# A change to a kernel

A Trainium2 kernel in raw Bass. Each change is traced through the code before it is run; then its result is given, and at the end why.

## The inputs

From the reference program:

~~~python
D_MODEL = 1024
BATCH = 1
SEQ = 512
DEPTH = 2
HEAD_DIM = 64
GROUP_HEADS = 4
GROUP_WIDTH = GROUP_HEADS * HEAD_DIM
N_MIXERS = 4
MIX_WIDTH = N_MIXERS * GROUP_WIDTH
DIFF_HALF = HEAD_DIM // 2
MLSTM_CHUNK = 64
MLSTM_CONV = 4
HGRN_KEY = 64
HGRN_CHUNK = 16
NSA_KV_DIM = HEAD_DIM
CMP_LEN = 32
CMP_STRIDE = 16
SEL_BLOCK = 64
SEL_TOPK = 16
WINDOW = 512
Q_BLOCK = 128
N_GROUPS = 4
EXPERTS_PER_GROUP = 8
TOPK_IN_GROUP = 2
D_EXPERT = 256
EPS = 1e-6
NEG_INF = -1e30
LB_FLOOR = 1e-30
F32 = jnp.float32
IN_WIDTHS = (
    GROUP_WIDTH, GROUP_WIDTH, GROUP_WIDTH,
    GROUP_WIDTH, GROUP_WIDTH, GROUP_WIDTH, GROUP_HEADS, GROUP_HEADS, GROUP_WIDTH,
    GROUP_HEADS * HGRN_KEY, GROUP_HEADS * HGRN_KEY, GROUP_WIDTH, GROUP_WIDTH,
    GROUP_WIDTH, 6 * NSA_KV_DIM, 3 * GROUP_HEADS,
)
IN_COLS = sum(IN_WIDTHS)
kernel_name = "hymba_style_diffattn_mlstm_hgrn2_nsa_hmoe"
~~~

The reference program's inputs, by name, type and shape:

~~~text
x: float32 [1, 512, 1024]
norm_mix: float32 [2, 1024]
norm_ffn: float32 [2, 1024]
w_in: float32 [2, 1024, 3476]
w_out: float32 [2, 1024, 1024]
diff_q_gain: float32 [2, 32]
diff_k_gain: float32 [2, 32]
diff_lambda: float32 [2, 4, 32]
diff_sub_gain: float32 [2, 4, 64]
mlstm_conv: float32 [2, 4, 512]
mlstm_gate_bias: float32 [2, 2, 4]
mlstm_out_gain: float32 [2, 4, 64]
hgrn_lower_bounds: float32 [2, 256]
hgrn_out_gain: float32 [2, 4, 64]
nsa_cmp_pos: float32 [2, 2, 32, 64]
nsa_cmp_w1: float32 [2, 2, 2048, 64]
nsa_cmp_w2: float32 [2, 2, 64, 64]
nsa_q_gain: float32 [2, 64]
nsa_k_gain: float32 [2, 3, 64]
nsa_out_gain: float32 [2, 4, 64]
moe_w_group: float32 [2, 1024, 4]
moe_b_group: float32 [2, 4]
moe_w_expert: float32 [2, 1024, 32]
moe_b_expert: float32 [2, 32]
moe_w_gate: float32 [2, 4, 8, 1024, 256]
moe_w_up: float32 [2, 4, 8, 1024, 256]
moe_w_down: float32 [2, 4, 8, 256, 1024]
~~~

## The kernel

This version passes the check below. Parts that the changes do not touch are left out, as marked.

~~~python
import math
from contextlib import ExitStack
import numpy as np
import concourse.bass as bass
from concourse import mybir
F32 = mybir.dt.float32
I32 = mybir.dt.int32
ALU = mybir.AluOpType
ACT = mybir.ActivationFunctionType
AX = mybir.AxisListType
LAYERS, SEQ, DIM = 2, 512, 1024
P = 128
NC = SEQ // P
KD = DIM // P
HEADS, HD = 4, 64
GW = HEADS * HD
HALF = HD // 2
IN_COLS = 3476
EPS = 1e-6
NEG = -1e30
CMP_LEN, CMP_STRIDE = 32, 16
NCMP = (SEQ - CMP_LEN) // CMP_STRIDE + 1
EXPERTS, GROUPS, PER_GROUP, FF = 32, 4, 8, 256
HB = 32
NB = SEQ // HB
LEVELS = 5
LN_SPLIT = 2.0 ** 50
AQ, AK, AV, BV, BI, BF, BO, CI, CG, DQ, KS, VS, KW, VW, DG, PW = (
    0, 256, 512, 768, 1024, 1028, 1032, 1288, 1544, 1800, 2056, 2120, 2184, 2248, 2312, 2324)
W_IN = [(0, 512), (2824, 384), (3208, 268), (512, 256), (768, 512), (1800, 512), (1280, 260), (1540, 260),
        (2312, 512)]
PROJ = [
# ... lines 33 to 42 left out
LOADS = len(W_IN) + 2
R_DQ, R_DK, R_NQ, R_NK, R_OG, R_BG, R_BE, R_LAM, RW = 0, 32, 64, 128, 320, 1344, 1348, 1380, 1508
C_NM, C_NF, C_CONV, C_POS, C_LB, C_GB, CW = 0, 8, 16, 32, 64, 68, 70
K_ID, K_LVL, K_CAUS, K_CMPB, K_CMPV, K_SEG, K_IOTA, KW_ALL = (
    0, 128, 896, 1024, 1520, 1644, 2156, 2164)
MAPS = []
# ... lines 49 to 54 left out
ITERS = [(m, c) for m in range(len(MAPS)) for c in range(NC)]
ST = 1200
MOE_UNROLL = 2
MOE_TILES = 12 * MOE_UNROLL
MOE_TURNS = EXPERTS // MOE_UNROLL
WOFF = [0, 512, 896, 1152]
ROOTS = 5
# ... lines 62 to 71 left out
def psum_plan():
    at, n = {}, 0
    def add(key):
        nonlocal n
        at[key] = n
        n += 1
    for l in range(LAYERS):
# ... lines 79 to 100 left out
        for kind, i in attention_order():
# ... lines 102 to 129 left out
        at[(l, "moe")] = n
        n += MOE_TILES * MOE_TURNS
    return at
class Steps:
    def __init__(self, eng, own):
        self.eng, self.own, self.n = eng, own, {}
    def count(self, ins, sem):
        ins.then_inc(sem, 1)
        self.n[id(sem)] = self.n.get(id(sem), 0) + 1
        return self.n[id(sem)]
    def then(self, ins, sem=None):
        sem = self.own if sem is None else sem
        self.eng.wait_ge(sem, self.count(ins, sem))
def build(nc, d, out):
    ctx = ExitStack()
    with ctx:
        def sb(name, shape, dt=F32):
            return ctx.enter_context(nc.sbuf_tensor(name, shape, dt))
        def sem(name):
            return ctx.enter_context(nc.semaphore(name))
        X = sb("X", [P, NC, DIM])
        hT = sb("hT", [P, KD, SEQ])
        K = sb("K", [P, KW_ALL])
        R = sb("R", [P, RW])
        C = sb("C", [P, CW])
        M = sb("area", [P, 39008])
        st = sb("stats", [P, ST])
        def area(a, shape):
            n = int(np.prod(shape))
            v = M[:, a:a + n]
            if len(shape) == 2:
                v = v.rearrange("p (a b) -> p a b", a=shape[0])
            if len(shape) == 3:
                v = v.rearrange("p (a b c) -> p a b c", a=shape[0], b=shape[1])
            return v
        tok = area(0, [NC, DIM])
        Pn = area(4096, [NC, PW])
        wring = area(13392, [2, KD, 512])
        bias = area(21584, [8, 512])
        QKT = area(25680, [8, SEQ])
# ... lines 170 to 181 left out
        WT = area(25680, [2, 1280])
        D = area(28240, [2, SEQ])
        E = area(35932, [2, SEQ])
# ... lines 185 to 191 left out
        A = area(31836, [HEADS, SEQ])
        St = area(21584, [2, 16, P])
        ering = area(0, [2, 6144])
        h2n = area(24576, [NC, DIM])
        actT = area(28672, [2, 2, SEQ])
        sil = area(30720, [2, SEQ])
        wr = area(31744, [KD, 36])
        rt = area(32100, [NC, 36])
        ident = K[:, K_ID:K_ID + P]
        caus = K[:, K_CAUS:K_CAUS + P]
        psum = [ctx.enter_context(nc.psum_tensor(f"bank{i}", [P, 512], F32)) for i in range(8)]
        at = psum_plan()
        at_st = [0]
        def small(*shape):
            n = int(np.prod(shape))
            v = st[:, at_st[0]:at_st[0] + n]
            at_st[0] += n
            if len(shape) == 2:
                v = v.rearrange("p (a b) -> p a b", a=shape[0])
            if len(shape) == 3:
                v = v.rearrange("p (a b c) -> p a b c", a=shape[0], b=shape[1])
            return v
# ... lines 214 to 223 left out
        rbest, rsecond, rmark, gprob, rx1 = (small(NC) for _ in range(5))
        ghot, rx0 = small(NC, GROUPS), small(NC, GROUPS)
        hot1, hot2, l8 = (small(NC, PER_GROUP) for _ in range(3))
        rx = (rx0, rx1)
        gate = small(NC, GROUPS, PER_GROUP)
        assert at_st[0] <= ST
        names = """h2_ready const_in x_in par_in w1_in bias_in wr_in out_done
# ... lines 231 to 234 left out
        full = [sem(f"bank_full{i}") for i in range(8)]
        free = [sem(f"bank_free{i}") for i in range(8)]
        w_in_sem = [sem(f"w_in{i}") for i in range(2)]
        e_in = [sem(f"expert_in{i}") for i in range(MOE_UNROLL)]
        def take(eng, key):
            n = at[key]
            if n >= 8:
                eng.wait_ge(free[n % 8], n // 8)
            return psum[n % 8]
        def filled(ins, key):
            ins.then_inc(full[at[key] % 8], 1)
        def ready(eng, key):
            n = at[key]
            eng.wait_ge(full[n % 8], n // 8 + 1)
            return psum[n % 8]
        def release(ins, key):
            ins.then_inc(free[at[key] % 8], 1)
        def copied(eng, key):
            n = at[key]
            eng.wait_ge(free[n % 8], n // 8 + 1)
        def experts_done(eng, l):
            n = at[(l, "moe")] + MOE_TILES - 1
            eng.wait_ge(free[n % 8], n // 8 + 1 + MOE_TILES // 8 * (MOE_TURNS - 1))
        def x_ready(eng, l):
            if l:
                experts_done(eng, l - 1)
            else:
                eng.wait_ge(s["x_in"], 16)
        PTILES = []
        for g, parts in enumerate(PROJ):
            for kind, a, n, what in parts:
                for c in range(NC if kind == "n" else 1):
                    PTILES.append((g, kind, a, n, what, c, what == "kv" or len(PTILES) % 2 == 1))
        def ptile(l, g, kind, what, c):
            return (l, "pn", g, c) if kind == "n" else (l, "pt", what)
        LAST_OF = {g: ptile(0, *[(t[0], t[1], t[4], t[5]) for t in PTILES if t[0] == g][-1])[1:]
# ... lines 271 to 275 left out
        block = ctx.enter_context(nc.Block())
        @block.sync
        def _(sp):
            sp.dma_start(X[:, :, :], d["x"].rearrange("(c p) n -> p c n", p=P)).then_inc(s["x_in"], 16)
            sp.dma_start(K[:, :], d["constants"]).then_inc(s["const_in"], 16)
            def load_expert(l, e, u):
                for n, name in enumerate(("moe_w_gate", "moe_w_up")):
                    sp.dma_start(ering[:, u, 2048 * n:2048 * n + 2048].rearrange("p (k f) -> p k f", k=KD),
                                 d[name][l, bass.ds(e, 1)].rearrange("e (k p) f -> p (e k) f", p=P)) \
                        .then_inc(e_in[u], 16)
                sp.dma_start(ering[:, u, 4096:6144].rearrange("p (k f) -> p k f", k=2),
                             d["moe_w_down"][l, bass.ds(e, 1)].rearrange("e (k p) f -> p (e k) f", p=P)) \
                    .then_inc(e_in[u], 16)
            for l in range(LAYERS):
                if l:
                    experts_done(sp, l - 1)
                sp.dma_start(R[:, :], d["rows"][l:l + 1, :].to_broadcast([P, RW])).then_inc(s["par_in"], 16)
                sp.dma_start(C[:, :], d["columns"][l]).then_inc(s["par_in"], 16)
                for n in range(LOADS):
                    j = l * LOADS + n
                    if n >= 2:
                        ready(sp, (l,) + LAST_OF[n - 2])
                    if n < len(W_IN):
                        a, w = W_IN[n]
                        src = d["w_in"][l, :, a:a + w].rearrange("(k p) n -> p k n", p=P)
                    else:
                        w = 512
                        a = 512 * (n - len(W_IN))
                        src = d["w_out"][l, :, a:a + w].rearrange("(k p) n -> p k n", p=P)
                    sp.dma_start(wring[:, j % 2, :, 0:w], src).then_inc(w_in_sem[j % 2], 16)
                    if n == 1:
                        for i in range(2):
                            sp.dma_start(w1[:, i], d["nsa_cmp_w1"][l, i].rearrange("(j p) m -> p j m", p=P)) \
                                .then_inc(s["w1_in"], 16)
                        sp.dma_start(w2[0:HD, :, :], d["nsa_cmp_w2"][l].rearrange("j k m -> k j m")) \
                            .then_inc(s["w1_in"], 16)
                        sp.dma_start(bias[:, :, :], d["alibi"].rearrange("p (n m) -> p n m", n=8)) \
                            .then_inc(s["bias_in"], 16)
                copied(sp, (l, "wo", NC - 1, 1))
                sp.dma_start(wr[:, :, 0:GROUPS], d["moe_w_group"][l].rearrange("(k p) n -> p k n", p=P)) \
                    .then_inc(s["wr_in"], 16)
                sp.dma_start(wr[:, :, GROUPS:], d["moe_w_expert"][l].rearrange("(k p) n -> p k n", p=P)) \
                    .then_inc(s["wr_in"], 16)
                base = at[(l, "moe")]
                for u in range(MOE_UNROLL):
                    load_expert(l, u, u)
                with sp.Fori(0, MOE_TURNS - 1) as turn:
                    for u in range(MOE_UNROLL):
                        n = base + 12 * u + 11
                        sp.wait_ge(full[n % 8], turn * (MOE_TILES // 8) + n // 8 + 1)
                        load_expert(l, turn * MOE_UNROLL + MOE_UNROLL + u, u)
            experts_done(sp, LAYERS - 1)
            sp.dma_start(out.rearrange("(c p) n -> p c n", p=P), X[:, :, :]).then_inc(s["out_done"], 16)
            sp.wait_ge(s["out_done"], 16)
        @block.tensor
        def _(pe):
            def to_channels(l, name, src):
                for k in range(KD):
                    t = take(pe, (l, name, k))
# ... lines 335 to 337 left out
            def loaded(j):
                pe.wait_ge(w_in_sem[j % 2], 16 * (j // 2 + 1))
# ... lines 340 to 496 left out
            def experts(l):
                base = at[(l, "moe")]
                per = MOE_TILES // 8
                with pe.Fori(0, MOE_TURNS) as turn:
                    for u in range(MOE_UNROLL):
                        w = ering[:, u, :]
                        pe.wait_ge(e_in[u], turn * 48 + 48 * (l * MOE_TURNS + 1))
                        for j in range(4):
                            n = base + 12 * u + j
                            pe.wait_ge(free[n % 8], turn * per + n // 8)
                            t = psum[n % 8]
                            fh, gu = j // 2, j % 2
                            for k in range(KD):
                                a = 2048 * gu + FF * k + P * fh
                                last = pe.matmul(t[:, :], w[:, a:a + P], hT[:, k, :],
                                                 start=(k == 0), stop=(k == KD - 1))
                            last.then_inc(full[n % 8], 1)
                        for j in (1, 3):
                            n = base + 12 * u + j
                            pe.wait_ge(free[n % 8], turn * per + n // 8 + 1)
                        for j in range(8):
                            n = base + 12 * u + 4 + j
                            pe.wait_ge(free[n % 8], turn * per + n // 8)
                            t = psum[n % 8]
                            c, dh = j // 2, j % 2
                            for k in range(2):
                                last = pe.matmul(t[:, :], actT[:, u, k, c * P:(c + 1) * P],
                                                 w[:, 4096 + 1024 * k + 512 * dh:4096 + 1024 * k + 512 * dh + 512],
                                                 start=(k == 0), stop=(k == 1))
                            last.then_inc(full[n % 8], 1)
            pe.wait_ge(s["const_in"], 16)
            for l in range(LAYERS):
                pe.wait_ge(s["h_ready"], l + 1)
# ... lines 530 to 559 left out
                for k in range(KD):
                    copied(pe, (l, "h2", k))
                pe.wait_ge(s["wr_in"], 32 * (l + 1))
                t = take(pe, (l, "rt"))
                for c in range(NC):
# ... lines 565 to 568 left out
                experts(l)
        @block.scalar
        def _(act):
# ... lines 572 to 575 left out
            def root(l, u, a):
                act.wait_ge(s["mean"], ROOTS * l + u + 1)
                act.activation(a, a, ACT.Sqrt).then_inc(s["root"], 1)
            def evens(l, name, col):
                for k in range(0, KD, 2):
                    t = ready(act, (l, name, k))
# ... lines 582 to 586 left out
            act.wait_ge(s["const_in"], 16)
            for l in range(LAYERS):
                x_ready(act, l)
                squares(l, tok)
                root(l, 0, ms[:, 0:NC])
                act.wait_ge(s["par_in"], 32 * (l + 1))
                evens(l, "ht", C_NM)
                for g, kind, a, n, what, c, vector in PTILES:
# ... lines 595 to 682 left out
                base = at[(l, "moe")]
                per = MOE_TILES // 8
                with act.Fori(0, MOE_TURNS) as turn:
                    for u in range(MOE_UNROLL):
                        for fh in range(2):
                            n = base + 12 * u + 2 * fh
                            p = n + 1 - 12
                            act.wait_ge(free[p % 8], turn * per + p // 8 + 1)
                            act.wait_ge(full[n % 8], turn * per + n // 8 + 1)
                            act.activation(sil[:, fh, :], psum[n % 8][:, :], ACT.Silu).then_inc(free[n % 8], 1)
        @block.vector
        def _(dve):
# ... lines 695 to 714 left out
            def mul(o, a, c):
                return dve.tensor_tensor(o, a, c, ALU.mult)
# ... lines 717 to 1013 left out
            def route(l):
                t = ready(dve, (l, "rt"))
                release(dve.tensor_tensor(rt[:, :, :], t[:, 0:36 * NC].rearrange("p (c n) -> p c n", c=NC),
                                          R[:, R_BG:R_BG + 36].rearrange("p (o n) -> p o n", o=1)
                                          .to_broadcast([P, NC, 36]), ALU.add), (l, "rt"))
                copied(dve, (l, "rt"))
                desc = K[:, K_IOTA:K_IOTA + PER_GROUP].rearrange("p (o n) -> p o n", o=1)
                def col(v, n):
                    return v.rearrange("p (c o) -> p c o", o=1).to_broadcast([P, NC, n])
                def first_best(v, n, best, hot):
                    then(dve.tensor_reduce(best, v, AX.X, ALU.max))
                    then(dve.tensor_tensor(hot, v, col(best, n), ALU.is_equal))
                    then(mul(hot, hot, desc[:, :, PER_GROUP - n:].to_broadcast([P, NC, n])))
                    then(dve.tensor_reduce(rmark, hot, AX.X, ALU.max))
                    then(dve.tensor_tensor(hot, hot, col(rmark, n), ALU.is_equal))
                first_best(rt[:, :, 0:GROUPS], GROUPS, rbest, ghot)
                dve.tensor_tensor(rx[0], rt[:, :, 0:GROUPS], col(rbest, GROUPS), ALU.subtract).then_inc(s["rt_x"], 1)
                dve.wait_ge(s["rt_e"], 2 * l + 1)
                then(dve.tensor_reduce(gprob, rx[0], AX.X, ALU.add))
                then(dve.reciprocal(gprob, gprob))
                gh4 = ghot.rearrange("p c (g o) -> p c g o", o=1).to_broadcast([P, NC, GROUPS, PER_GROUP])
                then(mul(gate[:, :, :, :], rt[:, :, GROUPS:].rearrange("p c (g e) -> p c g e", g=GROUPS), gh4))
                then(dve.tensor_reduce(l8, gate[:, :, :, :].rearrange("p c g e -> p c e g"), AX.X, ALU.add))
                first_best(l8, PER_GROUP, rbest, hot1)
                then(dve.scalar_tensor_tensor(l8, hot1, -3e38, l8, ALU.mult, ALU.add))
                first_best(l8, PER_GROUP, rsecond, hot2)
                dve.tensor_tensor(rx[1], rsecond, rbest, ALU.subtract).then_inc(s["rt_x"], 1)
                dve.wait_ge(s["rt_e"], 2 * l + 2)
                then(dve.tensor_scalar(rbest, rx[1], 1.0, None, ALU.add))
                then(dve.reciprocal(rbest, rbest))
                then(mul(gprob, gprob, rbest))
                then(mul(rx[1], rx[1], gprob))
                then(mul(hot1, hot1, col(gprob, PER_GROUP)))
                then(mul(hot2, hot2, col(rx[1], PER_GROUP)))
                then(dve.tensor_tensor(hot1, hot1, hot2, ALU.add))
                h4 = hot1.rearrange("p c (o e) -> p c o e", o=1).to_broadcast([P, NC, GROUPS, PER_GROUP])
                then(mul(gate[:, :, :, :], h4, gh4))
            def experts(l):
                base = at[(l, "moe")]
                per = MOE_TILES // 8
                G = gate[:, :, :, :].rearrange("p c g e -> p c (g e)")
                with dve.Fori(0, MOE_TURNS) as turn:
                    for u in range(MOE_UNROLL):
                        for fh in range(2):
                            n = base + 12 * u + 2 * fh
                            dve.wait_ge(free[n % 8], turn * per + n // 8 + 1)
                            dve.wait_ge(full[(n + 1) % 8], turn * per + (n + 1) // 8 + 1)
                            mul(actT[:, u, fh, :], sil[:, fh, :], psum[(n + 1) % 8][:, :]) \
                                .then_inc(free[(n + 1) % 8], 1)
                        for j in range(8):
                            n = base + 12 * u + 4 + j
                            c, dh = j // 2, j % 2
                            dve.wait_ge(full[n % 8], turn * per + n // 8 + 1)
                            x = X[:, c, 512 * dh:512 * dh + 512]
                            dve.scalar_tensor_tensor(x, psum[n % 8][:, :],
                                                     G[:, c, bass.ds(turn * MOE_UNROLL + u, 1)], x,
                                                     ALU.mult, ALU.add).then_inc(free[n % 8], 1)
            dve.wait_ge(s["const_in"], 16)
            for l in range(LAYERS):
                x_ready(dve, l)
                normalise(l, 0, tok, s["h_ready"])
                dve.wait_ge(s["par_in"], 32 * (l + 1))
                odds(l, "ht", C_NM)
                for g, kind, a, n, what, c, vector in PTILES:
# ... lines 1078 to 1111 left out
_NAMED = ["x", "w_in", "w_out", "nsa_cmp_w1", "nsa_cmp_w2", "moe_w_group", "moe_w_expert",
          "moe_w_gate", "moe_w_up", "moe_w_down"]
def _constants():
# ... lines 1115 to 1118 left out
    s_, t_ = p[:, None], p[None, :]
# ... lines 1120 to 1126 left out
    tokens = P * np.arange(NC)[None, :, None] + p[:, None, None]
# ... lines 1128 to 1135 left out
    d = (p[:, None] + (SEQ - P) - np.arange(SEQ)[None, :]).astype(np.float32)
# ... lines 1137 to 1151 left out
def kernel(**inputs):
# ... lines 1153 to 1162 left out
    d = {n: nc.dram_tensor(n, a.shape, mybir.dt.from_np(a.dtype), kind="ExternalInput").ap()
         for n, a in arrays.items()}
    out = nc.dram_tensor("out", (SEQ, DIM), F32, kind="ExternalOutput").ap()
# ... lines 1166 to 1169 left out
~~~

## The check

Each version is built for the chip and then run in the instruction-level simulator with its race detector on. The run must end, and the outputs must be finite and agree with the reference within bounds. A version can fail by a data race, a semaphore race, a deadlock, NaN or inf, wrong values, a read of memory that it has not written, or a refusal by the build. The simulator fills memory that was never written with NaN and refuses most reads of bytes that still belong to an earlier tile.

## Change 1, to the kernel above

~~~diff
--- before.py
+++ after.py
@@ -43,8 +43,10 @@
 LOADS = len(W_IN) + 2
 R_DQ, R_DK, R_NQ, R_NK, R_OG, R_BG, R_BE, R_LAM, RW = 0, 32, 64, 128, 320, 1344, 1348, 1380, 1508
 C_NM, C_NF, C_CONV, C_POS, C_LB, C_GB, CW = 0, 8, 16, 32, 64, 68, 70
-K_ID, K_LVL, K_CAUS, K_CMPB, K_CMPV, K_SEG, K_IOTA, KW_ALL = (
-    0, 128, 896, 1024, 1520, 1644, 2156, 2164)
+K_ID, K_LVL, K_CAUS, K_CMPB, K_CMPV, K_SEG, K_IOTA = (
+    0, 128, 896, 1024, 1520, 1644, 2156)
+K_SLOT, K_BLK, K_THR, K_UP, K_FOLD, K_T2, K_T4, K_HALF, K_OOB, KW_ALL = (
+    2164, 2292, 2344, 2352, 2480, 2544, 2552, 2560, 2561, 2562)
 MAPS = []
 for _h in range(HEADS):
     for _c in range(2):
@@ -53,10 +55,12 @@
     for _c in range(2):
         MAPS.append((4 + _h // 2, 6 + _c, 64 * (_h % 2), HD, (VS, VW)[_c], HEADS + _h, 12 + _h))
 ITERS = [(m, c) for m in range(len(MAPS)) for c in range(NC)]
-ST = 1200
-MOE_UNROLL = 2
-MOE_TILES = 12 * MOE_UNROLL
-MOE_TURNS = EXPERTS // MOE_UNROLL
+ST = 1560
+SLOTS = 64
+BLOCKS = 48
+TABW = BLOCKS + 4
+OUTSIDE = 8192
+PEEL = 4
 WOFF = [0, 512, 896, 1152]
 ROOTS = 5
 def attention_order():
@@ -127,8 +131,8 @@
         for k in range(KD):
             add((l, "h2", k))
         add((l, "rt"))
-        at[(l, "moe")] = n
-        n += MOE_TILES * MOE_TURNS
+        add((l, "rk"))
+        add((l, "rb"))
     return at
 class Steps:
     def __init__(self, eng, own):
@@ -191,14 +195,35 @@
         kn = area(30800, [2, NC, P])
         A = area(31836, [HEADS, SEQ])
         St = area(21584, [2, 16, P])
-        ering = area(0, [2, 6144])
-        h2n = area(24576, [NC, DIM])
-        actT = area(28672, [2, 2, SEQ])
-        sil = area(30720, [2, SEQ])
-        wr = area(31744, [KD, 36])
-        rt = area(32100, [NC, 36])
+        wgu = area(0, [2, KD, 2 * FF])
+        wdn = area(8192, [2, 2, DIM])
+        h2n = area(13392, [NC, DIM])
+        gi = area(21584, [TABW]).bitcast(I32)
+        si = area(21636, [TABW]).bitcast(I32)
+        ebt = area(21688, [TABW])[0:1, :].bitcast(I32)
+        hots = area(21744, [NC, 2 * EXPERTS])
+        hots8 = area(21744, [2 * NC, EXPERTS])
+        rk = area(22000, [NC + 1, EXPERTS])
+        nblk = area(22160, [EXPERTS])
+        bend = area(22192, [EXPERTS])
+        bst = area(22224, [EXPERTS])
+        selsum = area(22256, [NC, EXPERTS])
+        oslot = area(22384, [2 * NC, P])
+        oblk = area(23408, [2 * NC, 3, TABW])
+        tab = area(24656, [3, TABW])
+        rtmp = area(25680, [BLOCKS * EXPERTS])
+        yc = area(25680, [NC, 2 * DIM])
+        wr = area(33872, [KD, 36])
+        rt = area(34160, [NC, 36])
+        hg = area(34304, [2, 512])
+        hgT = area(35328, [2, 4, P])
+        au = area(36352, [2, 512])
+        ysb = area(37376, [2, 512])
+        sil = area(38400, [2, P])
+        actT = area(38656, [2, P])
         ident = K[:, K_ID:K_ID + P]
         caus = K[:, K_CAUS:K_CAUS + P]
+        index = sb("index", [P, 2, 2], I32)
         psum = [ctx.enter_context(nc.psum_tensor(f"bank{i}", [P, 512], F32)) for i in range(8)]
         at = psum_plan()
         at_st = [0]
@@ -226,16 +251,24 @@
         hot1, hot2, l8 = (small(NC, PER_GROUP) for _ in range(3))
         rx = (rx0, rx1)
         gate = small(NC, GROUPS, PER_GROUP)
+        rank, blk, quot = (small(2 * NC) for _ in range(3))
+        ebf = small(TABW)
+        oblk8 = small(2 * NC, EXPERTS)
         assert at_st[0] <= ST
-        names = """h2_ready const_in x_in par_in w1_in bias_in wr_in out_done
+        names = """h2_ready h2_out sel_ready ob_ready route_ready x_new const_in x_in par_in w1_in bias_in wr_in out_done
             act_own dve_own ss mean root h_ready kvs qkn_ready ck_n cs_x cs_e cs_p gsig exp_done
             lam_d lam_e conv_m silu_m gate_a gate_b gate_r en_d vm_ready md me w_ready
             lb_a lb_b hsig hF hln hx he hqk hst hq_in sq ysq y_ready rt_x rt_e""".split()
         s = {n: sem(n) for n in names}
         full = [sem(f"bank_full{i}") for i in range(8)]
         free = [sem(f"bank_free{i}") for i in range(8)]
+        yc_in = [sem(f"yc_in{c}") for c in range(NC)]
         w_in_sem = [sem(f"w_in{i}") for i in range(2)]
-        e_in = [sem(f"expert_in{i}") for i in range(MOE_UNROLL)]
+        moe = [{n: sem(f"{n}_{l}") for n in """tr_full tr_copied au_full au_copied fold_full silu_done act_ready
+            y_full y_copied gather0 gather1 scatter0 scatter1 gu_in0 gu_in1 dn_in0 dn_in1 gather_index scatter_index""".split()}
+               for l in range(LAYERS)]
+        h_rows = nc.dram_tensor("h_rows", (2 * SEQ, 512), F32, kind="Internal").ap()
+        y_rows = nc.dram_tensor("y_rows", (4 * SEQ, 512), F32, kind="Internal").ap()
         def take(eng, key):
             n = at[key]
             if n >= 8:
@@ -252,14 +285,22 @@
         def copied(eng, key):
             n = at[key]
             eng.wait_ge(free[n % 8], n // 8 + 1)
-        def experts_done(eng, l):
-            n = at[(l, "moe")] + MOE_TILES - 1
-            eng.wait_ge(free[n % 8], n // 8 + 1 + MOE_TILES // 8 * (MOE_TURNS - 1))
         def x_ready(eng, l):
             if l:
-                experts_done(eng, l - 1)
+                eng.wait_ge(s["x_new"], l)
             else:
                 eng.wait_ge(s["x_in"], 16)
+        def pairs(eng, l):
+            eng.wait_ge(s["route_ready"], l + 1)
+            return eng.value_load(ebt[0:1, BLOCKS:BLOCKS + 1], min_val=7, max_val=BLOCKS // 2 - 1)
+        def gathered(e, u):
+            return 16 * (e // 2 + 1) if isinstance(e, int) else e * 8 + (16 - 8 * u)
+        def blocks(eng, last_pair, step):
+            for e in range(PEEL):
+                step(e, e % 2)
+            with eng.Fori(PEEL // 2, last_pair + 1) as turn:
+                for u in range(2):
+                    step(turn * 2 + u, u)
         PTILES = []
         for g, parts in enumerate(PROJ):
             for kind, a, n, what in parts:
@@ -278,31 +319,52 @@
         def _(sp):
             sp.dma_start(X[:, :, :], d["x"].rearrange("(c p) n -> p c n", p=P)).then_inc(s["x_in"], 16)
             sp.dma_start(K[:, :], d["constants"]).then_inc(s["const_in"], 16)
-            def load_expert(l, e, u):
-                for n, name in enumerate(("moe_w_gate", "moe_w_up")):
-                    sp.dma_start(ering[:, u, 2048 * n:2048 * n + 2048].rearrange("p (k f) -> p k f", k=KD),
-                                 d[name][l, bass.ds(e, 1)].rearrange("e (k p) f -> p (e k) f", p=P)) \
-                        .then_inc(e_in[u], 16)
-                sp.dma_start(ering[:, u, 4096:6144].rearrange("p (k f) -> p k f", k=2),
-                             d["moe_w_down"][l, bass.ds(e, 1)].rearrange("e (k p) f -> p (e k) f", p=P)) \
-                    .then_inc(e_in[u], 16)
+            def load_in(l, n):
+                j = l * LOADS + n
+                if n >= 2:
+                    ready(sp, (l,) + LAST_OF[n - 2])
+                if n < len(W_IN):
+                    a, w = W_IN[n]
+                    src = d["w_in"][l, :, a:a + w].rearrange("(k p) n -> p k n", p=P)
+                else:
+                    w = 512
+                    a = 512 * (n - len(W_IN))
+                    src = d["w_out"][l, :, a:a + w].rearrange("(k p) n -> p k n", p=P)
+                sp.dma_start(wring[:, j % 2, :, 0:w], src).then_inc(w_in_sem[j % 2], 16)
+            def load_experts(l):
+                m = moe[l]
+                last_pair = pairs(sp, l)
+                def step(e, u):
+                    x = sp.value_load(ebt[0:1, bass.ds(e, 1)], min_val=0, max_val=EXPERTS - 1)
+                    if not isinstance(e, int) or e >= 2:
+                        sp.wait_ge(m["au_full"], e - 1)
+                    for i, name in enumerate(("moe_w_gate", "moe_w_up")):
+                        sp.dma_start(wgu[:, u, :, FF * i:FF * (i + 1)],
+                                     d[name][l, bass.ds(x, 1)].rearrange("e (k p) f -> p (e k) f", p=P)) \
+                            .then_inc(m[f"gu_in{u}"], 16)
+                    if not isinstance(e, int) or e >= 2:
+                        sp.wait_ge(m["y_full"], e - 1)
+                    sp.dma_start(wdn[:, u, :, :],
+                                 d["moe_w_down"][l, bass.ds(x, 1)].rearrange("e (k p) f -> p (e k) f", p=P)) \
+                        .then_inc(m[f"dn_in{u}"], 16)
+                blocks(sp, last_pair, step)
+                if l + 1 < LAYERS:
+                    for i in range(2):
+                        load_in(l + 1, i)
+                for u in range(2):
+                    sp.wait_ge(m[f"scatter{u}"], last_pair * 16 + 16)
+                sp.wait_ge(m["scatter_index"], last_pair * 2 + 3)
+                for c in range(NC):
+                    sp.dma_start(yc[:, c, :], y_rows[4 * P * c:4 * P * (c + 1), :]
+                                 .rearrange("(p j) n -> p (j n)", j=4)).then_inc(yc_in[c], 16)
             for l in range(LAYERS):
                 if l:
-                    experts_done(sp, l - 1)
+                    sp.wait_ge(s["x_new"], l)
                 sp.dma_start(R[:, :], d["rows"][l:l + 1, :].to_broadcast([P, RW])).then_inc(s["par_in"], 16)
                 sp.dma_start(C[:, :], d["columns"][l]).then_inc(s["par_in"], 16)
                 for n in range(LOADS):
-                    j = l * LOADS + n
-                    if n >= 2:
-                        ready(sp, (l,) + LAST_OF[n - 2])
-                    if n < len(W_IN):
-                        a, w = W_IN[n]
-                        src = d["w_in"][l, :, a:a + w].rearrange("(k p) n -> p k n", p=P)
-                    else:
-                        w = 512
-                        a = 512 * (n - len(W_IN))
-                        src = d["w_out"][l, :, a:a + w].rearrange("(k p) n -> p k n", p=P)
-                    sp.dma_start(wring[:, j % 2, :, 0:w], src).then_inc(w_in_sem[j % 2], 16)
+                    if l == 0 or n >= 2:
+                        load_in(l, n)
                     if n == 1:
                         for i in range(2):
                             sp.dma_start(w1[:, i], d["nsa_cmp_w1"][l, i].rearrange("(j p) m -> p j m", p=P)) \
@@ -316,15 +378,11 @@
                     .then_inc(s["wr_in"], 16)
                 sp.dma_start(wr[:, :, GROUPS:], d["moe_w_expert"][l].rearrange("(k p) n -> p k n", p=P)) \
                     .then_inc(s["wr_in"], 16)
-                base = at[(l, "moe")]
-                for u in range(MOE_UNROLL):
-                    load_expert(l, u, u)
-                with sp.Fori(0, MOE_TURNS - 1) as turn:
-                    for u in range(MOE_UNROLL):
-                        n = base + 12 * u + 11
-                        sp.wait_ge(full[n % 8], turn * (MOE_TILES // 8) + n // 8 + 1)
-                        load_expert(l, turn * MOE_UNROLL + MOE_UNROLL + u, u)
-            experts_done(sp, LAYERS - 1)
+                sp.wait_ge(s["h2_ready"], l + 1)
+                sp.dma_start(h_rows.rearrange("(c p t) n -> p c (t n)", p=P, t=2), h2n[:, :, :]) \
+                    .then_inc(s["h2_out"], 16)
+                load_experts(l)
+            sp.wait_ge(s["x_new"], LAYERS)
             sp.dma_start(out.rearrange("(c p) n -> p c n", p=P), X[:, :, :]).then_inc(s["out_done"], 16)
             sp.wait_ge(s["out_done"], 16)
         @block.tensor
@@ -494,36 +552,80 @@
                                                  St[64 * o:64 * o + HD, hp, i, 64 * o:64 * o + HD],
                                                  start=False, stop=True, tile_position=(64 * o, j * HB))
                         filled(last, (l, "ho", c, o))
+            def route(l):
+                t = take(pe, (l, "rk"))
+                pe.wait_ge(s["sel_ready"], l + 1)
+                one = K[:, K_IOTA + PER_GROUP - 1:K_IOTA + PER_GROUP].to_broadcast([P, P])
+                for c in range(NC + 1):
+                    before = min(c, NC)
+                    for i in range(before):
+                        last = pe.matmul(t[:, EXPERTS * c:EXPERTS * (c + 1)], one, selsum[:, i, :],
+                                         start=(i == 0), stop=(c == NC and i == NC - 1))
+                    if c < NC:
+                        last = pe.matmul(t[:, EXPERTS * c:EXPERTS * (c + 1)], K[:, K_UP:K_UP + P], selsum[:, c, :],
+                                         start=(c == 0), stop=True)
+                filled(last, (l, "rk"))
+                t = take(pe, (l, "rb"))
+                pe.wait_ge(s["ob_ready"], l + 1)
+                for i in range(2 * NC):
+                    last = pe.matmul(t[:, 0:3 * TABW], oslot[:, i, :],
+                                     oblk[:, i, :, :].rearrange("p a b -> p (a b)"),
+                                     start=(i == 0), stop=(i == 2 * NC - 1))
+                filled(last, (l, "rb"))
             def experts(l):
-                base = at[(l, "moe")]
-                per = MOE_TILES // 8
-                with pe.Fori(0, MOE_TURNS) as turn:
-                    for u in range(MOE_UNROLL):
-                        w = ering[:, u, :]
-                        pe.wait_ge(e_in[u], turn * 48 + 48 * (l * MOE_TURNS + 1))
-                        for j in range(4):
-                            n = base + 12 * u + j
-                            pe.wait_ge(free[n % 8], turn * per + n // 8)
-                            t = psum[n % 8]
-                            fh, gu = j // 2, j % 2
-                            for k in range(KD):
-                                a = 2048 * gu + FF * k + P * fh
-                                last = pe.matmul(t[:, :], w[:, a:a + P], hT[:, k, :],
-                                                 start=(k == 0), stop=(k == KD - 1))
-                            last.then_inc(full[n % 8], 1)
-                        for j in (1, 3):
-                            n = base + 12 * u + j
-                            pe.wait_ge(free[n % 8], turn * per + n // 8 + 1)
-                        for j in range(8):
-                            n = base + 12 * u + 4 + j
-                            pe.wait_ge(free[n % 8], turn * per + n // 8)
-                            t = psum[n % 8]
-                            c, dh = j // 2, j % 2
-                            for k in range(2):
-                                last = pe.matmul(t[:, :], actT[:, u, k, c * P:(c + 1) * P],
-                                                 w[:, 4096 + 1024 * k + 512 * dh:4096 + 1024 * k + 512 * dh + 512],
-                                                 start=(k == 0), stop=(k == 1))
-                            last.then_inc(full[n % 8], 1)
+                m = moe[l]
+                last_pair = pairs(pe, l)
+                for i in range(8):
+                    last = max(v for v in at.values() if v % 8 == i and v <= at[(l, "rb")])
+                    pe.wait_ge(free[i], last // 8 + 1)
+                def turn_tokens(e, u):
+                    half = e // 2 if isinstance(e, int) else None
+                    pe.wait_ge(m[f"gather{u}"], gathered(e, u))
+                    if not isinstance(e, int) or e >= 2:
+                        pe.wait_ge(m["tr_copied"], e - 1)
+                    for k in range(4):
+                        last = pe.transpose(psum[u][:, k * P:(k + 1) * P], hg[:, u, k * P:(k + 1) * P], ident)
+                    last.then_inc(m["tr_full"], 1)
+                def down(e, u):
+                    static = isinstance(e, int)
+                    pe.wait_ge(m["act_ready"], e + 1)
+                    pe.wait_ge(m[f"dn_in{u}"], gathered(e, u))
+                    if not static or e >= 2:
+                        pe.wait_ge(m["y_copied"], e - 1)
+                    for k in range(2):
+                        for j in range(2):
+                            last = pe.matmul(psum[6 + u][SLOTS * j:SLOTS * (j + 1), :],
+                                             actT[:, u, SLOTS * k:SLOTS * (k + 1)],
+                                             wdn[:, u, k, 512 * j:512 * (j + 1)], start=(k == 0), stop=(k == 1),
+                                             tile_position=(0, SLOTS * j))
+                    last.then_inc(m["y_full"], 1)
+                def step(e, u):
+                    static = isinstance(e, int)
+                    pe.wait_ge(m["tr_copied"], e + 1)
+                    pe.wait_ge(m[f"gu_in{u}"], gathered(e, u) * 2)
+                    if not static or e >= 2:
+                        pe.wait_ge(m["au_copied"], e - 1)
+                    for k in range(4):
+                        for j in range(2):
+                            last = pe.matmul(psum[2 + u][SLOTS * j:SLOTS * (j + 1), :],
+                                             hgT[:, u, k, SLOTS * j:SLOTS * (j + 1)], wgu[:, u, 4 * j + k, :],
+                                             start=(k == 0), stop=(k == 3), tile_position=(0, SLOTS * j))
+                    last.then_inc(m["au_full"], 1)
+                    turn_tokens(e + 1, 1 - u)
+                    if not static or e >= 1:
+                        down(e - 1, 1 - u)
+                    pe.wait_ge(m["au_copied"], e + 1)
+                    if not static or e >= 2:
+                        pe.wait_ge(m["act_ready"], e - 1)
+                    for k in range(4):
+                        last = pe.matmul(psum[4 + u][:, SLOTS * k:SLOTS * (k + 1)], au[:, u, k * P:(k + 1) * P],
+                                         K[:, K_FOLD:K_FOLD + SLOTS], start=True, stop=True)
+                    last.then_inc(m["fold_full"], 1)
+                turn_tokens(0, 0)
+                blocks(pe, last_pair, step)
+                pe.wait_ge(m["gather1"], last_pair * 16 + 32)
+                pe.wait_ge(m["gather_index"], last_pair * 2 + 5)
+                down(last_pair * 2 + 1, 1)
             pe.wait_ge(s["const_in"], 16)
             for l in range(LAYERS):
                 pe.wait_ge(s["h_ready"], l + 1)
@@ -566,7 +668,42 @@
                         last = pe.matmul(t[:, 36 * c:36 * c + 36], hT[:, k, c * P:(c + 1) * P], wr[:, k, :],
                                          start=(k == 0), stop=(k == KD - 1))
                 filled(last, (l, "rt"))
+                route(l)
                 experts(l)
+        @block.gpsimd
+        def _(pool):
+            last_h_row, last_y_row = pool.to_reg(2 * SEQ - 1), pool.to_reg(4 * SEQ - 1)
+            for l in range(LAYERS):
+                m = moe[l]
+                last_pair = pairs(pool, l)
+                pool.wait_ge(s["h2_out"], 16 * (l + 1))
+                def next_column(table, i, e, u, done, filled):
+                    if not isinstance(e, int) or e >= 1:
+                        pool.wait_ge(m[f"{done}{1 - u}"], gathered(e - 1, 1 - u))
+                    pool.wait_ge(m[filled], e + 1)
+                    pool.tensor_copy(index[:, i, 1 - u:2 - u], table[:, bass.ds(e + 1, 1)]).then_inc(m[filled], 1)
+                def gather(e, u):
+                    if not isinstance(e, int) or e >= 2:
+                        pool.wait_ge(m["tr_full"], e - 1)
+                    next_column(gi, 0, e, u, "gather", "gather_index")
+                    pool.indirect_dma_start(
+                        out=hg[:, u, :], out_offset=None, in_=h_rows,
+                        in_offset=bass.IndirectOffsetOnAxis(ap=index[:, 0, u:u + 1], axis=0),
+                        bounds_check=last_h_row, oob_is_err=False).then_inc(m[f"gather{u}"], 16)
+                def step(e, u):
+                    gather(e + 2, u)
+                    pool.wait_ge(m["y_copied"], e + 1)
+                    next_column(si, 1, e, u, "scatter", "scatter_index")
+                    pool.indirect_dma_start(
+                        out=y_rows, out_offset=bass.IndirectOffsetOnAxis(ap=index[:, 1, u:u + 1], axis=0),
+                        in_=ysb[:, u, :], in_offset=None,
+                        bounds_check=last_y_row, oob_is_err=False).then_inc(m[f"scatter{u}"], 16)
+                for i, table in enumerate((gi, si)):
+                    pool.tensor_copy(index[:, i, 0:1], table[:, 0:1]) \
+                        .then_inc(m[("gather_index", "scatter_index")[i]], 1)
+                for e in range(2):
+                    gather(e, e)
+                blocks(pool, last_pair, step)
         @block.scalar
         def _(act):
             sc = Steps(act, s["act_own"])
@@ -584,6 +721,28 @@
                     else:
                         ins = act.activation(hT[:, k, :], t[:, :], ACT.Copy, scale=C[:, col + k:col + k + 1])
                     release(ins, (l, name, k))
+            def experts(l):
+                m = moe[l]
+                last_pair = pairs(act, l)
+                def outputs(e, u):
+                    act.wait_ge(m["y_full"], e + 1)
+                    if not isinstance(e, int) or e >= 2:
+                        act.wait_ge(m[f"scatter{u}"], gathered(e - 2, u))
+                    act.activation(ysb[:, u, :], psum[6 + u][:, :], ACT.Copy).then_inc(m["y_copied"], 1)
+                def step(e, u):
+                    static = isinstance(e, int)
+                    act.wait_ge(m["au_full"], e + 1)
+                    if not static or e >= 2:
+                        act.wait_ge(m["fold_full"], e - 1)
+                    act.activation(au[:, u, :], psum[2 + u][:, :], ACT.Copy).then_inc(m["au_copied"], 1)
+                    if not static or e >= 1:
+                        outputs(e - 1, 1 - u)
+                    act.wait_ge(m["fold_full"], e + 1)
+                    if not static or e >= 2:
+                        act.wait_ge(m["act_ready"], e - 1)
+                    act.activation(sil[:, u, :], psum[4 + u][:, 0:P], ACT.Silu).then_inc(m["silu_done"], 1)
+                blocks(act, last_pair, step)
+                outputs(last_pair * 2 + 1, 1)
             act.wait_ge(s["const_in"], 16)
             for l in range(LAYERS):
                 x_ready(act, l)
@@ -680,16 +839,7 @@
                     act.wait_ge(s["rt_x"], 2 * l + i + 1)
                     a = rx[i]
                     act.activation(a, a, ACT.Exp).then_inc(s["rt_e"], 1)
-                base = at[(l, "moe")]
-                per = MOE_TILES // 8
-                with act.Fori(0, MOE_TURNS) as turn:
-                    for u in range(MOE_UNROLL):
-                        for fh in range(2):
-                            n = base + 12 * u + 2 * fh
-                            p = n + 1 - 12
-                            act.wait_ge(free[p % 8], turn * per + p // 8 + 1)
-                            act.wait_ge(full[n % 8], turn * per + n // 8 + 1)
-                            act.activation(sil[:, fh, :], psum[n % 8][:, :], ACT.Silu).then_inc(free[n % 8], 1)
+                experts(l)
         @block.vector
         def _(dve):
             sv = Steps(dve, s["dve_own"])
@@ -1043,31 +1193,95 @@
                 then(dve.reciprocal(rbest, rbest))
                 then(mul(gprob, gprob, rbest))
                 then(mul(rx[1], rx[1], gprob))
-                then(mul(hot1, hot1, col(gprob, PER_GROUP)))
-                then(mul(hot2, hot2, col(rx[1], PER_GROUP)))
-                then(dve.tensor_tensor(hot1, hot1, hot2, ALU.add))
-                h4 = hot1.rearrange("p c (o e) -> p c o e", o=1).to_broadcast([P, NC, GROUPS, PER_GROUP])
-                then(mul(gate[:, :, :, :], h4, gh4))
+                for i, hot in enumerate((hot1, hot2)):
+                    last = mul(hots[:, :, EXPERTS * i:EXPERTS * (i + 1)].rearrange("p c (g e) -> p c g e", g=GROUPS),
+                               hot.rearrange("p c (o e) -> p c o e", o=1).to_broadcast([P, NC, GROUPS, PER_GROUP]),
+                               gh4)
+                then(last)
+                dve.tensor_tensor(selsum[:, :, :], hots[:, :, 0:EXPERTS], hots[:, :, EXPERTS:], ALU.add) \
+                    .then_inc(s["sel_ready"], 1)
+                t = ready(dve, (l, "rk"))
+                release(dve.tensor_copy(rk[:, :, :].rearrange("p a b -> p (a b)"), t[:, 0:(NC + 1) * EXPERTS]),
+                        (l, "rk"))
+                copied(dve, (l, "rk"))
+                thr = K[:, K_THR:K_THR + 8].rearrange("p (o n) -> p o n", o=1)
+                def up(v, n):
+                    return v.rearrange("p (a o) -> p a o", o=1).to_broadcast([v.shape[0], v.shape[1], n])
+                cmp = rtmp[:, 0:8 * EXPERTS].rearrange("p (a b) -> p a b", b=8)
+                then(dve.tensor_tensor(cmp, up(rk[:, NC, :], 8), thr.to_broadcast([P, EXPERTS, 8]), ALU.is_gt))
+                then(dve.tensor_reduce(nblk, cmp, AX.X, ALU.add))
+                then(dve.tensor_tensor_scan(bend, K[:, K_IOTA + PER_GROUP - 1:K_IOTA + PER_GROUP]
+                                            .to_broadcast([P, EXPERTS]), nblk, 0.0, ALU.mult, ALU.add))
+                then(dve.tensor_tensor(bst, bend, nblk, ALU.subtract))
+                for i in range(2):
+                    last = mul(oslot[:, i::2, 0:EXPERTS], hots8[:, i::2, :], rk[:, 0:NC, :])
+                mul(oblk8, hots8[:, :, :], bst.rearrange("p (o e) -> p o e", o=1).to_broadcast([P, 2 * NC, EXPERTS]))
+                then(dve.memset(hg[:, :, :], 0.0))
+                dve.tensor_reduce(rank, oslot[:, :, 0:EXPERTS], AX.X, ALU.add)
+                then(dve.tensor_reduce(blk, oblk8, AX.X, ALU.add))
+                c8 = rtmp[:, 0:64].rearrange("p (a b) -> p a b", b=8)
+                then(dve.tensor_tensor(c8, up(rank, 8), thr.to_broadcast([P, 8, 8]), ALU.is_ge))
+                then(dve.tensor_reduce(quot, c8, AX.X, ALU.add))
+                then(dve.tensor_tensor(blk, blk, quot, ALU.add))
+                dve.tensor_scalar(blk, blk, -1.0, None, ALU.add)
+                then(dve.tensor_scalar(quot, quot, -float(SLOTS), float(SLOTS), ALU.mult, ALU.add))
+                then(dve.tensor_tensor(rank, rank, quot, ALU.add))
+                dve.tensor_tensor(oslot[:, :, :], K[:, K_SLOT:K_SLOT + P].rearrange("p (o n) -> p o n", o=1)
+                                  .to_broadcast([P, 8, P]), up(rank, P), ALU.is_equal)
+                then(dve.tensor_tensor(oblk[:, :, 2, :], K[:, K_BLK:K_BLK + TABW].rearrange("p (o n) -> p o n", o=1)
+                                       .to_broadcast([P, 8, TABW]), up(blk, TABW), ALU.is_equal))
+                mul(oblk[:, :, 0, :], oblk[:, :, 2, :], up(K[:, K_T2:K_T2 + 8], TABW))
+                mul(oblk[:, :, 1, :], oblk[:, :, 2, :], up(K[:, K_T4:K_T4 + 8], TABW)).then_inc(s["ob_ready"], 1)
+                eb = rtmp[0:1, :].rearrange("p (b e) -> p b e", e=EXPERTS)
+                be = bend[0:1, :]
+                then(dve.tensor_tensor(eb, be.rearrange("p (o e) -> p o e", o=1).to_broadcast([1, BLOCKS, EXPERTS]),
+                                       up(K[0:1, K_BLK:K_BLK + BLOCKS], EXPERTS), ALU.is_le))
+                then(dve.tensor_reduce(ebf[0:1, 0:BLOCKS], eb, AX.X, ALU.add))
+                then(dve.tensor_scalar(ebf[0:1, 0:BLOCKS], ebf[0:1, 0:BLOCKS], float(EXPERTS - 1), None, ALU.min))
+                then(dve.tensor_tensor(rtmp[0:1, 0:BLOCKS // 2 - 1], be[:, EXPERTS - 1:].to_broadcast([1, BLOCKS // 2 - 1]),
+                                       K[0:1, K_BLK + 2:K_BLK + BLOCKS:2], ALU.is_gt))
+                then(dve.tensor_reduce(ebf[0:1, BLOCKS:BLOCKS + 1], rtmp[0:1, 0:BLOCKS // 2 - 1], AX.X, ALU.add))
+                dve.tensor_copy(ebt[0:1, 0:BLOCKS + 1], ebf[0:1, 0:BLOCKS + 1])
+                t = ready(dve, (l, "rb"))
+                release(dve.tensor_copy(tab[:, :, :].rearrange("p a b -> p (a b)"), t[:, 0:3 * TABW]), (l, "rb"))
+                copied(dve, (l, "rb"))
+                then(dve.tensor_scalar(tab[:, 2, :], tab[:, 2, :], -1.0, 1.0, ALU.mult, ALU.add))
+                then(dve.tensor_scalar(tab[:, 2, :], tab[:, 2, :], K[:, K_OOB:K_OOB + 1],
+                                       K[:, K_HALF:K_HALF + 1], ALU.mult, ALU.add))
+                for i in range(2):
+                    last = dve.tensor_tensor(tab[:, i, :], tab[:, i, :], tab[:, 2, :], ALU.add)
+                then(last)
+                dve.tensor_copy(gi, tab[:, 0, :])
+                dve.tensor_copy(si, tab[:, 1, :]).then_inc(s["route_ready"], 1)
             def experts(l):
-                base = at[(l, "moe")]
-                per = MOE_TILES // 8
-                G = gate[:, :, :, :].rearrange("p c g e -> p c (g e)")
-                with dve.Fori(0, MOE_TURNS) as turn:
-                    for u in range(MOE_UNROLL):
-                        for fh in range(2):
-                            n = base + 12 * u + 2 * fh
-                            dve.wait_ge(free[n % 8], turn * per + n // 8 + 1)
-                            dve.wait_ge(full[(n + 1) % 8], turn * per + (n + 1) // 8 + 1)
-                            mul(actT[:, u, fh, :], sil[:, fh, :], psum[(n + 1) % 8][:, :]) \
-                                .then_inc(free[(n + 1) % 8], 1)
-                        for j in range(8):
-                            n = base + 12 * u + 4 + j
-                            c, dh = j // 2, j % 2
-                            dve.wait_ge(full[n % 8], turn * per + n // 8 + 1)
-                            x = X[:, c, 512 * dh:512 * dh + 512]
-                            dve.scalar_tensor_tensor(x, psum[n % 8][:, :],
-                                                     G[:, c, bass.ds(turn * MOE_UNROLL + u, 1)], x,
-                                                     ALU.mult, ALU.add).then_inc(free[n % 8], 1)
+                m = moe[l]
+                last_pair = pairs(dve, l)
+                gain = C[:, C_NF:C_NF + KD].rearrange("p (j k o) -> p k j o", j=2, o=1) \
+                    .to_broadcast([P, 4, 2, SLOTS])
+                def tokens(e, u):
+                    static = isinstance(e, int)
+                    dve.wait_ge(m["tr_full"], e + 1)
+                    if not static or e >= 2:
+                        dve.wait_ge(m["au_full"], e - 1)
+                    mul(hgT[:, u].rearrange("p k (j n) -> p k j n", j=2),
+                        psum[u][:, :].rearrange("p (k j n) -> p k j n", k=4, j=2), gain) \
+                        .then_inc(m["tr_copied"], 1)
+                def step(e, u):
+                    tokens(e + 1, 1 - u)
+                    dve.wait_ge(m["silu_done"], e + 1)
+                    if not isinstance(e, int) or e >= 2:
+                        dve.wait_ge(m["y_full"], e - 1)
+                    mul(actT[:, u, :], sil[:, u, :], psum[4 + u][:, P:2 * P]).then_inc(m["act_ready"], 1)
+                tokens(0, 0)
+                blocks(dve, last_pair, step)
+                for c in range(NC):
+                    dve.wait_ge(yc_in[c], 16 * (l + 1))
+                    for j, w in enumerate((gprob, rx[1])):
+                        ins = dve.scalar_tensor_tensor(X[:, c, :], yc[:, c, DIM * j:DIM * (j + 1)], w[:, c:c + 1],
+                                                       X[:, c, :], ALU.mult, ALU.add)
+                        if j == 0:
+                            then(ins)
+                ins.then_inc(s["x_new"], 1)
             dve.wait_ge(s["const_in"], 16)
             for l in range(LAYERS):
                 x_ready(dve, l)
@@ -1133,6 +1347,16 @@
     k[:, K_CMPV:K_CMPV + NC * NCMP] = v.reshape(P, -1)
     k[:, K_SEG:K_SEG + SEQ] = np.arange(SEQ) % HB != 0
     k[:, K_IOTA:K_IOTA + PER_GROUP] = np.arange(PER_GROUP, 0, -1)
+    k[:, K_SLOT:K_SLOT + P] = np.arange(P) % SLOTS
+    k[:, K_BLK:K_BLK + TABW] = np.arange(TABW)
+    k[:, K_THR:K_THR + 8] = SLOTS * np.arange(8)
+    k[:, K_UP:K_UP + P] = s_ < t_
+    k[:, K_FOLD:K_FOLD + SLOTS] = s_ % SLOTS == np.arange(SLOTS)[None, :]
+    token = P * (np.arange(2 * NC) // 2)[None, :] + s_
+    k[:, K_T2:K_T2 + 2 * NC] = 2 * token
+    k[:, K_T4:K_T4 + 2 * NC] = 4 * token + 2 * (np.arange(2 * NC) % 2)[None, :]
+    k[:, K_HALF] = p // SLOTS
+    k[:, K_OOB] = OUTSIDE + p
     d = (p[:, None] + (SEQ - P) - np.arange(SEQ)[None, :]).astype(np.float32)
     al = np.stack([np.where(d >= 0, -sl * d, np.float32(NEG)) for sl in np.concatenate([diff, nsa])], 1)
     return k, al.reshape(P, -1).astype(np.float32)
~~~

### Trace

1. The hunks in order.
- Constants: `K` grows to 2562 columns, `ST` to 1560; `SLOTS`, `BLOCKS`, `PEEL` are new.
- `psum_plan`: the `moe` tiles go, `rk` and `rb` come.
- Areas: `wgu`, `wdn`, routing tables, `yc`, `hg`, `hgT`, `au`, `ysb`, `sil`, `actT`; `index` is a tensor of its own; `h2n` moves to 13392, `wr` to 33872.
- New smalls, 19 semaphores per layer, `yc_in`, DRAM `h_rows` and `y_rows`.
- `x_new` replaces `experts_done`; `pairs`, `gathered`, `blocks`.
- Sync: expert loads per block, early `load_in`, `yc` loads, `h_rows` store.
- Tensor: `route`, block pipeline on banks 0 to 7.
- GpSimd: gathers and scatters.
- Scalar and Vector: block steps, routing arithmetic, the final add into `X`.
- `_constants`: the new columns.

2. Space. 4096 + 4096 + 2562 + 1508 + 70 + 39008 + 1560 + 4, and 128 for `scratch`, = 53032 words = 212128 bytes. The Trainium skill, "SBUF — State Buffer", gives about 208 KiB usable, about 212,800 bytes, so about 700 bytes remain. The smalls grow by 24 + 52 + 256 = 332 against 360 more in `ST`. Apart from `rtmp` under `yc` and `hots8` on `hots`, the new areas do not overlap: `wdn` ends at 12288, `oslot` at 23408, `oblk` at 24656, `yc` at 33872, `wr` at 34160, `actT` at 38912 of 39008.

3. Aliases.
- Does the early `load_in(l + 1, 1)` (j = 12, slot 0, words 13392 to 17488) overwrite `h2n` during the `h_rows` store? Sync has waited on `au_full`, which follows `tr_copied`, `tr_full`, the gather and `pool.wait_ge(s["h2_out"], ...)`. The store has completed.
- `yc` over `rtmp`: the loads follow the scatters, which follow `route_ready`.
- Layer 1's `bias` load covers `gi`, `si`, `ebt`. It follows `x_new`. The last `gi` read is covered by `pe.wait_ge(m["gather_index"], last_pair * 2 + 5)` before the last `down`, the last `si` read by the `scatter_index` wait on Sync.
- The writers of `h2n`, now over `wring`, and the increment of `h2_ready` are in left-out lines.

4. Routing values. `K_UP` is s < t, so `rk[t, c]` counts earlier tokens per expert and `rk[:, 4]` is the total. The five groups share one bank but each closes before the next `start`. For rank 70: `quot` = 2, `blk` = `bst` + 1, slot = 70 − 128 + 64 = 6, as intended. `hots8` index 2c + i matches `K_T2` and `K_T4`. An empty slot gets 8192 + p + half, above both bounds. The slice `K_BLK + 2:K_BLK + BLOCKS:2` is 2 to 46, 23 entries. A total of 16 blocks gives `last_pair` 7 and last block B = 15; a total of 33 gives 16 and B = 33. Both cover the total, and 7 equals `min_val`.

5. Vector neighbours. The Trainium skill, "VectorE: DVE Perf Modes", warns that a read after a write on the same engine needs a semaphore or an intervening op. The unflagged `oslot` and `oblk8` products are followed by `then(dve.memset(hg...))` before the reductions. The `rank` reduce is followed by `then(...reduce(blk...))`, the `blk` −1 by `then(...quot...)`, and the `oslot` compare by `then(...oblk[:, :, 2, :]...)`. The `ebt` and `gi` copies precede the `route_ready` increment on the same FIFO queue. In the final add, j = 0 has `then(ins)`, and j = 1 is followed by another chunk. Each of these reads has a wait between it and its writer.

6. Data layout. Partition p of `hg` holds slot p % 64, half j = p // 64, so channel block 4j + k matches both `gain` and `wgu[:, u, 4 * j + k, :]`. The two interleaved groups write partitions 0 to 63 and 64 to 127. The Trainium skill, "PSUM — Partial Sum Buffer", states that groups in different quadrants of a bank are independent. The fold puts gate in columns 0 to 127 and up in 128 to 255, as `sil` and `actT` read them. The scatter row 4·token + 2i + half lands at `DIM * i` of `yc`, with weights `gprob` and `rx[1]`. All 2048 rows get one writer. Skipped gather rows hold the memset zero or an earlier finite row, so no NaN enters `hgT`.

7. Counts. `gathered` for e = 2t + u gives 16t + 16, equal to the static form.
- Gathers run 0 to B + 2. With `last_pair` = 7, the odd ones 1 to 17 are nine, 144 = 7·16 + 32. `gather_index` ends at 1 + 18 = 19 = 14 + 5.
- Scatters are eight per parity, 128 = 7·16 + 16; `scatter_index` ends at 17 = 14 + 3.
- Gather B + 2 waits `tr_full` ≥ B + 1, and Tensor reaches B + 2.
- The highest table column is 47 + 3 = 50, below 52.
- Unguarded dynamic waits start at e = 4, so `outputs(3)` waits on scatter 1 at 16.

8. Index slots. Gather e waits `gather_index` ≥ e + 1, the copy into slot u, before its DMA reads it. The new copy into slot 1 − u follows the wait on gather e − 1. Layer 1's first copies follow `route_ready` 2, downstream of the two final index waits of step 3.

9. Double buffers. `hg` waits on `tr_full` e − 1; banks 0 and 1 on `tr_copied`; `hgT` and `wgu` on `au_full`; banks 2 and 3 on `au_copied`; `au` on `fold_full`; banks 4 and 5 and `sil` on `act_ready`; `actT` and `wdn` on `y_full`; banks 6 and 7 on `y_copied`; `ysb` on the scatter of e − 2. Could Scalar and Vector read bank 4 + u together? Vector waits `silu_done` ≥ e + 1 first. A new DMA on `gu_in`, `dn_in`, `gather` or `scatter` is issued only after the waiters on the earlier value have passed.

10. Progress at e = 5. Tensor needs `gu_in1` of block 5. Sync needed `y_full` ≥ 3 in its step 4 (`down(2)`, Tensor step 3) and `au_full` ≥ 4, both past. `turn_tokens(6)` needs gather 6 from GpSimd step 4, which follows its step 3 wait `y_copied` ≥ 4. That comes from `outputs(3)` in Scalar step 4, after `down(3)` in Tensor step 4. `down(4)` needs `act_ready` ≥ 5 from Vector step 4, after `tokens(5)` and the fold of block 4. Every need points backwards. In the tail, `down(B)`, `outputs(B)` and scatter B follow in a line.

11. Removed blocks. The `moe` increments of `full` and `free` leave with their plan entries, so `take` stays consistent, and Tensor waits for the last release of all eight banks before the pipeline. Vector's last read of bank 0 precedes layer 1's `h_ready` on its queue. `x_new` replaces every `experts_done`. GpSimd touches no PSUM. On register use by `value_load` and on a step-0 stationary operand (`one`), the Trainium skill does not say.

12. Weighing. No printed line yields a race, a stall or a wrong value. The riskiest new access is the early `wring` load over `h2n`, closed by `pool.wait_ge(s["h2_out"], 16 * (l + 1))` through `au_full`. The remaining risk lies in the left-out writers of `h2n`, the margin of about 700 bytes and the builder's handling of registers. The version is expected to pass.

Verdict before the run: it passes the check (chance of passing: 70 in 100).

### Result

The version passed the check.

## Why change 1 passed

A near version failed with a data race:

~~~text
RaceCondition: Single-core race (core 0)
WRITE(area) without proper synchronization with prior op READ(area) which is Pool instruction #143, but this WRITE is only synchronized with Pool instructions through #141. The current op is SDMA packets on HWDGE queue of SP (qSPDynamicHW) engines 0,1,2,3,4,5,6,7,8,9,10,11,12,13,14,15 (#135 on engine 0).
Prior Instruction I-4888 :  PL TensorCopy out=[dt.int32@index_set:[[4, 128], [1, 1]]] in=[dt.int32@area_set:R[Pool_tmp_4893][[39008, 128], [1, 1]]]  update:S[gather_index_0]++1
[cut]
~~~

From that version to this one:

~~~diff
--- before.py
+++ after.py
@@ -354,5 +354,5 @@
                 for u in range(2):
                     sp.wait_ge(m[f"scatter{u}"], last_pair * 16 + 16)
-                sp.wait_ge(m["y_full"], last_pair * 2 + 2)
+                sp.wait_ge(m["scatter_index"], last_pair * 2 + 3)
                 for c in range(NC):
                     sp.dma_start(yc[:, c, :], y_rows[4 * P * c:4 * P * (c + 1), :]
@@ -625,4 +625,5 @@
                 blocks(pe, last_pair, step)
                 pe.wait_ge(m["gather1"], last_pair * 16 + 32)
+                pe.wait_ge(m["gather_index"], last_pair * 2 + 5)
                 down(last_pair * 2 + 1, 1)
             pe.wait_ge(s["const_in"], 16)
~~~

The easiest place to break is layer 1's `bias` load, an SP DMA into `area(21584, [8, 512])`. It overwrites `gi` (21584) and `si` (21636), which GpSimd reads in `next_column`. Rule, from the message: the DMA's write must be synchronized with the completion of every earlier read of the same bytes by a compute instruction.

The near version's message names a Pool `TensorCopy` from `area` into `index` that updates `gather_index_0`, so a read of `gi`. The SP write was synchronized only through Pool #141, not #143. Of the SP writes whose areas are printed, only `bias` covers `gi`.

That version lacked `pe.wait_ge(m["gather_index"], last_pair * 2 + 5)`. For `last_pair` 7, gathers 0 to 17 make 18 copies; with the first, 19 = 14 + 5. In the near version only 18 were covered, through the wait in gather 17's `next_column`. With it the chain is last copy, last `down`, `y_full`, `outputs`, `y_copied`, last scatter, SP.

In the near version the last scatter's place behind the last `gi` copy in Pool's queue does not stand in. The Trainium skill, "GPSIMD Engine Reference", says consecutive Pool instructions are no barrier between cores, and completion gates only what waits on the semaphore. Harm on a chip is not run.

The other differing line, `sp.wait_ge(m["scatter_index"], last_pair * 2 + 3)`, covers the last `si` copy directly on SP: 1 + 16 = 17. That copy follows the last `gi` copy on Pool, so this line may order the `gi` read as well. The two runs change both lines together and do not show which line alone removes the message.

The trace in hindsight. The forecast was right. Step 3 decided it by naming both final index waits as cover for the `bias` load; step 7's counts 19 and 17 hold. Step 12 ranked the early `wring` load over `h2n` as riskiest; the near run shows the race lay in the last `gi` read. Steps 3 (writers of `h2n`, `h2_ready`) and 11 (`h_ready`) rested on left-out lines. The pass settles, for the build and the simulator only, the SBUF margin, the `value_load` registers, the step-0 operand `one` and the `h2n` writers.

To carry over. When a software-pipelined loop reads a table ahead and a later DMA reuses the table's bytes, count the reader's increments to the last trip, the look-ahead copy whose result is never used included, and find upstream of the DMA a wait on that final value, or another wait or an explicit drain that covers that last read.
